# Fast-FIR convolution kernel: PSUM split into two pools with seeded accumulation, merged strided prep operations, and a rearranged per-node schedule

A Trainium2 kernel in Tile, reviewed for correctness before it was run.

## The reference

~~~python
import numpy as np
def setup_inputs():
    B, S, D, K = 8, 4096, 512, 8
    return {
        "x": np.random.randn(B, S, D).astype(np.float32),
        "kernel": np.random.randn(K, D, D).astype(np.float32),
    }
def reference(x, kernel):
    B, S, D = x.shape
    K = kernel.shape[0]
    out = np.zeros_like(x)
    for k in range(K):
        if k == 0:
            shifted = x
        else:
            shifted = np.concatenate([np.zeros((B, k, D), dtype=np.float32), x[:, :-k, :]], axis=1)
        out += np.matmul(shifted, kernel[k])
    return out.astype(np.float32)
import numpy as _np_drawn
_drawn = setup_inputs
def setup_inputs():
    _np_drawn.random.seed(254267279)
    return _drawn()
~~~

## The kernel before

This version passed the check below.

~~~python
from contextlib import ExitStack
import concourse.bass as bass
import concourse.tile as tile
from concourse import bass_utils, mybir
from concourse._compat import with_exitstack
from concourse.masks import make_identity
LO, HI, MID = 0, 1, 2
@with_exitstack
def kernel_body(
    ctx: ExitStack,
    tc: tile.TileContext,
    x: bass.AP,
    kernel: bass.AP,
    out: bass.AP,
):
    nc = tc.nc
    B, S, D = x.shape
    K = kernel.shape[0]
    P = 128
    DC = D // P
    RUN = B * S // P
    G = S // RUN
    NIT = RUN // K
    assert K == 8 and D == 512 and S % RUN == 0 and RUN % K == 0
    bf = mybir.dt.bfloat16
    f32 = mybir.dt.float32
    ADD = mybir.AluOpType.add
    SUB = mybir.AluOpType.subtract
    MUL = mybir.AluOpType.mult
    PSUM = bass.MemoryType.PSUM
    xr = x.rearrange("b (g t) d -> (b g) t d", t=RUN)
    orr = out.rearrange("b (g t) d -> (b g) t d", t=RUN)
    kr = kernel.rearrange("k (c p) d -> p c k d", p=P)
    wpool = ctx.enter_context(tc.tile_pool(name="w", bufs=1))
    spool = ctx.enter_context(tc.tile_pool(name="s", bufs=1))
    xpool = ctx.enter_context(tc.tile_pool(name="x", bufs=2))
    ppool = ctx.enter_context(tc.tile_pool(name="p", bufs=4, space=PSUM))
    ctx.enter_context(tc.manual_schedule())
    ident = spool.tile([P, P], bf, name="ident")
    make_identity(nc, ident)
    zero = spool.tile([P, D], bf, name="zero")
    nc.vector.memset(zero, 0.0)
    W = {}
    for a in (MID, LO, HI):
        for b_ in (MID, LO, HI):
            for c_ in (MID, LO, HI):
                W[a, b_, c_] = wpool.tile([P, DC, D], bf, name=f"w{a}{b_}{c_}")
    XT = spool.tile([P, K, D], bf, name="XT")
    D4 = spool.tile([P, K, D], bf, name="D4")
    D42 = spool.tile([P, K, D], bf, name="D42")
    D421 = spool.tile([P, K, D], bf, name="D421")
    D41 = spool.tile([P, 4, D], bf, name="D41")
    D2 = spool.tile([P, 5, D], bf, name="D2")
    D21 = spool.tile([P, 4, D], bf, name="D21")
    D1 = spool.tile([P, 2, D], bf, name="D1")
    def tt(o, a, b, op):
        nc.vector.tensor_tensor(out=o, in0=a, in1=b, op=op)
    for _ in range(4):
        pw = ppool.tile([P, 2, D], f32, name="pp")
        for h in range(2):
            nc.tensor.matmul(pw[:, h], lhsT=ident, rhs=zero, start=True, stop=True)
    def load_x(i, h):
        xin = xpool.tile([P, 4, D], bf, name="xin")
        if i >= 0:
            nc.gpsimd.dma_start(out=xin, in_=xr[:, K * i + 4 * h:K * i + 4 * h + 4, :])
        else:
            nc.vector.memset(xin, 0.0)
            for b in range(B):
                nc.gpsimd.dma_start(
                    out=xin[b * G + 1:(b + 1) * G],
                    in_=xr[b * G:(b + 1) * G - 1, RUN - 8 + 4 * h:RUN - 4 + 4 * h, :])
        return xin
    def transpose_x(xin, h):
        nc.sync.dma_start_transpose(
            out=XT[:, 4 * h:4 * h + 4, :].rearrange("p j (c m) -> p (j c) m", m=P),
            in_=xin.rearrange("p j d -> p (j d)"))
    def prep_m():
        tt(D1[:, 0], XT[:, 7], XT[:, 0], SUB)
        tt(D1[:, 1], XT[:, 0], XT[:, 1], SUB)
        tt(D2[:, 0:2], XT[:, 6:8], XT[:, 0:2], ADD)
        tt(D2[:, 2:4], XT[:, 0:2], XT[:, 2:4], ADD)
    def prep_d27():
        tt(D2[:, 4], XT[:, 5], XT[:, 7], ADD)
    def prep_d21():
        tt(D21[:, 0], D2[:, 4], D2[:, 0], SUB)
        tt(D21[:, 1:4], D2[:, 0:3], D2[:, 1:4], SUB)
    def prep_d4(h):
        a, b = (XT[:, 4:8], XT[:, 0:4]) if h == LO else (XT[:, 0:4], XT[:, 4:8])
        tt(D4[:, 4 * h:4 * h + 4], a, b, ADD)
    def prep_d41_d42(h):
        if h == LO:
            tt(D41[:, 0], D4[:, 7], D4[:, 0], SUB)
            tt(D41[:, 1], D4[:, 0], D4[:, 1], SUB)
            tt(D42[:, 0:2], D4[:, 6:8], D4[:, 0:2], ADD)
            tt(D42[:, 2:4], D4[:, 0:2], D4[:, 2:4], ADD)
        else:
            tt(D41[:, 2:4], D4[:, 3:5], D4[:, 4:6], SUB)
            tt(D42[:, 4:8], D4[:, 2:6], D4[:, 4:8], ADD)
    def prep_d421(h):
        if h == LO:
            tt(D421[:, 0], D42[:, 7], D42[:, 0], SUB)
            tt(D421[:, 1:4], D42[:, 0:3], D42[:, 1:4], SUB)
        else:
            tt(D421[:, 4:8], D42[:, 3:7], D42[:, 4:8], SUB)
    xi = [load_x(-1, 0), load_x(-1, 1)]
    for h in range(2):
        transpose_x(xi[h], h)
    tt(D4[:, 5:8], XT[:, 1:4], XT[:, 5:8], ADD)
    tt(D42[:, 7], D4[:, 5], D4[:, 7], ADD)
    tt(D2[:, 4], XT[:, 5], XT[:, 7], ADD)
    xi = [load_x(0, 0), load_x(0, 1)]
    transpose_x(xi[0], 0)
    prep_m()
    prep_d4(LO)
    prep_d21()
    prep_d41_d42(LO)
    transpose_x(xi[1], 1)
    prep_d4(HI)
    xi = [load_x(1, 0), load_x(1, 1)]
    with tc.tile_pool(name="wt", bufs=1) as tp:
        for c in range(DC):
            halves = []
            for h in range(2):
                wt = tp.tile([P, 4, D], f32, name="wt", bufs=3)
                nc.sync.dma_start(out=wt, in_=kr[:, c, 4 * h:4 * h + 4, :])
                halves.append(wt)
            mid4 = tp.tile([P, 4, D], f32, name="mid4")
            tt(mid4, halves[0], halves[1], SUB)
            for a, A in ((MID, mid4), (LO, halves[1]), (HI, halves[0])):
                mid2 = tp.tile([P, 2, D], f32, name="mid2", bufs=2)
                tt(mid2, A[:, 0:2], A[:, 2:4], SUB)
                for b_, V in ((MID, mid2), (LO, A[:, 2:4]), (HI, A[:, 0:2])):
                    tt(W[a, b_, MID][:, c], V[:, 0], V[:, 1], ADD)
                    nc.scalar.copy(out=W[a, b_, LO][:, c], in_=V[:, 1])
                    nc.scalar.mul(out=W[a, b_, HI][:, c], in_=V[:, 0], mul=-1.0)
    mpool = ctx.enter_context(tc.tile_pool(name="m", bufs=3))
    cpool = ctx.enter_context(tc.tile_pool(name="c", bufs=2))
    ypool = ctx.enter_context(tc.tile_pool(name="y", bufs=4))
    def product(bank, comp, w, start):
        for c in range(DC):
            nc.tensor.matmul(bank, lhsT=comp[:, c * P:(c + 1) * P], rhs=w[:, c, :],
                             start=start and c == 0, stop=c == DC - 1,
                             skip_group_check=True)
    class Node:
        pass
    def streams(a):
        if a == MID:
            return (XT[:, 0], [D1[:, 0], D1[:, 1]], [D2[:, 0], D2[:, 2]],
                    [D21[:, j] for j in range(4)])
        o = 4 * a
        return (D4[:, o], [D41[:, 2 * a], D41[:, 2 * a + 1]], [D42[:, o], D42[:, o + 2]],
                [D421[:, o + j] for j in range(4)])
    def node_u(i, a):
        n = Node()
        n.i, n.a, n.s = i, a, streams(a)
        n.q = ppool.tile([P, 2, D], f32, name="pp")
        product(n.q[:, 1], n.s[0], W[a, MID, MID], True)
        nc.scalar.copy(out=n.q[:, 0], in_=n.q[:, 1])
        return n
    def node_a(n):
        product(n.q[:, 0], n.s[1][0], W[n.a, MID, LO], False)
        product(n.q[:, 1], n.s[1][1], W[n.a, MID, HI], False)
        n.ts = cpool.tile([P, 2, D], f32, name="ts")
        nc.scalar.copy(out=n.ts, in_=n.q)
        n.p = {}
    def node_v(n, b_):
        n.p[b_] = p = ppool.tile([P, 2, D], f32, name="pp")
        product(p[:, 1], n.s[2][b_], W[n.a, b_, MID], True)
        tt(p, p[:, 1:2].to_broadcast([P, 2, D]), n.ts, ADD if b_ == LO else SUB)
    ms = {}
    def node_l(n, b_, j):
        product(n.p[b_][:, j], n.s[3][2 * b_ + j], W[n.a, b_, j], False)
    def node_e(n, b_):
        p = n.p[b_]
        if n.a == MID:
            ms[b_] = mpool.tile([P, 2, D], f32, name="ms")
            nc.scalar.copy(out=ms[b_], in_=p)
        else:
            y = ypool.tile([P, 2, D], f32, name="y")
            tt(y, p, ms[b_], ADD if n.a == LO else SUB)
            t0 = K * n.i + 4 * n.a + 2 * b_
            nc.sync.dma_start(out=orr[:, t0:t0 + 2, :], in_=y)
    order = [(i, a) for i in range(NIT) for a in (MID, LO, HI)]
    nodes = [node_u(*order[0])]
    node_a(nodes[0])
    node_v(nodes[0], 0)
    node_v(nodes[0], 1)
    nodes.append(node_u(*order[1]))
    for k, (i, a) in enumerate(order):
        cur = nodes[k]
        nxt = nodes[k + 1] if k + 1 < len(order) else None
        last = i + 1 == NIT
        if a == MID and not last:
            transpose_x(xi[0], 0)
        node_l(cur, 0, LO)
        node_l(cur, 0, HI)
        node_e(cur, 0)
        if nxt:
            node_a(nxt)
        if a == MID:
            prep_d421(LO)
        elif not last and a == LO:
            prep_m()
            prep_d4(LO)
        elif not last:
            prep_d21()
            prep_d41_d42(LO)
        if nxt:
            node_v(nxt, 0)
            node_v(nxt, 1)
        if a == MID:
            prep_d41_d42(HI)
            prep_d27()
        elif a == LO:
            prep_d421(HI)
        elif not last:
            prep_d4(HI)
        node_l(cur, 1, LO)
        if k + 2 < len(order):
            nodes.append(node_u(*order[k + 2]))
        node_l(cur, 1, HI)
        node_e(cur, 1)
        if a == LO and not last:
            transpose_x(xi[1], 1)
            if i + 2 < NIT:
                xi = [load_x(i + 2, 0), load_x(i + 2, 1)]
_INS = ['x', 'kernel']
_OUTS = [((8, 4096, 512), 'float32')]
def kernel(**inputs):
    import numpy as _np
    import concourse.bacc as _bacc
    import concourse.tile as _tile
    from concourse import mybir as _mybir
    from concourse.bass_utils import run_bass_kernel_spmd as _run
    nc = _bacc.Bacc("TRN2", target_bir_lowering=False, num_devices=1)
    arrays, args = {}, []
    for name in _INS:
        a = _np.ascontiguousarray(inputs[name])
        if a.dtype.kind in "iu":
            a = a.astype(_np.int64)
        arrays[f"in_{name}_dram"] = a
        args.append(nc.dram_tensor(f"in_{name}_dram", a.shape, _mybir.dt.from_np(a.dtype), kind="ExternalInput").ap())
    for i, (shape, dtype) in enumerate(_OUTS):
        dt = _mybir.dt.from_np(_np.dtype(dtype))
        args.append(nc.dram_tensor(f"out_{i}_dram", shape, dt, kind="ExternalOutput").ap())
    with _tile.TileContext(nc) as tc:
        kernel_body(tc, *args)
    r = _run(nc, [arrays], core_ids=[0])
    got = tuple(r.results[0][f"out_{i}_dram"] for i in range(len(_OUTS)))
    return got[0]
~~~

## The change

The change shortens the critical chain of each node. The second-level term is accumulated in its own PSUM tile `qq`, and `node_seed` copies it into the product banks so that `node_v` accumulates on top; VectorE then adds only one half-width difference `dts`. The small VectorE prep operations are merged through strided and reversed views (`pairs`, `7::-7`, `7:0:-6`), with D2 laid out from the wrap element upward. The prep calls and ScalarE evacuations are rearranged around the matmuls to balance the engines.

~~~diff
--- before.py
+++ after.py
@@ -33,9 +33,10 @@
     kr = kernel.rearrange("k (c p) d -> p c k d", p=P)
     wpool = ctx.enter_context(tc.tile_pool(name="w", bufs=1))
     spool = ctx.enter_context(tc.tile_pool(name="s", bufs=1))
     xpool = ctx.enter_context(tc.tile_pool(name="x", bufs=2))
-    ppool = ctx.enter_context(tc.tile_pool(name="p", bufs=4, space=PSUM))
+    ppool = ctx.enter_context(tc.tile_pool(name="p", bufs=3, space=PSUM))
+    qpool = ctx.enter_context(tc.tile_pool(name="q", bufs=1, space=PSUM))
     ctx.enter_context(tc.manual_schedule())
     ident = spool.tile([P, P], bf, name="ident")
     make_identity(nc, ident)
     zero = spool.tile([P, D], bf, name="zero")
@@ -54,10 +55,10 @@
     D21 = spool.tile([P, 4, D], bf, name="D21")
     D1 = spool.tile([P, 2, D], bf, name="D1")
     def tt(o, a, b, op):
         nc.vector.tensor_tensor(out=o, in0=a, in1=b, op=op)
-    for _ in range(4):
-        pw = ppool.tile([P, 2, D], f32, name="pp")
+    for k in range(4):
+        pw = ppool.tile([P, 2, D], f32, name="pp") if k else qpool.tile([P, 2, D], f32, name="qq")
         for h in range(2):
             nc.tensor.matmul(pw[:, h], lhsT=ident, rhs=zero, start=True, stop=True)
     def load_x(i, h):
         xin = xpool.tile([P, 4, D], bf, name="xin")
@@ -73,48 +74,49 @@
     def transpose_x(xin, h):
         nc.sync.dma_start_transpose(
             out=XT[:, 4 * h:4 * h + 4, :].rearrange("p j (c m) -> p (j c) m", m=P),
             in_=xin.rearrange("p j d -> p (j d)"))
+    def pairs(z):
+        return z.rearrange("p (a b) d -> p a (b d)", b=2)
     def prep_m():
-        tt(D1[:, 0], XT[:, 7], XT[:, 0], SUB)
-        tt(D1[:, 1], XT[:, 0], XT[:, 1], SUB)
-        tt(D2[:, 0:2], XT[:, 6:8], XT[:, 0:2], ADD)
-        tt(D2[:, 2:4], XT[:, 0:2], XT[:, 2:4], ADD)
+        tt(D1[:, 0:2], XT[:, 7::-7], XT[:, 0:2], SUB)
+        tt(pairs(D2[:, 1:5]), pairs(XT)[:, 3::-3], pairs(XT)[:, 0:2], ADD)
     def prep_d27():
-        tt(D2[:, 4], XT[:, 5], XT[:, 7], ADD)
+        tt(D2[:, 0], XT[:, 5], XT[:, 7], ADD)
     def prep_d21():
-        tt(D21[:, 0], D2[:, 4], D2[:, 0], SUB)
-        tt(D21[:, 1:4], D2[:, 0:3], D2[:, 1:4], SUB)
+        tt(D21[:, 0:4], D2[:, 0:4], D2[:, 1:5], SUB)
     def prep_d4(h):
         a, b = (XT[:, 4:8], XT[:, 0:4]) if h == LO else (XT[:, 0:4], XT[:, 4:8])
         tt(D4[:, 4 * h:4 * h + 4], a, b, ADD)
-    def prep_d41_d42(h):
+    def prep_d41(h):
         if h == LO:
-            tt(D41[:, 0], D4[:, 7], D4[:, 0], SUB)
-            tt(D41[:, 1], D4[:, 0], D4[:, 1], SUB)
-            tt(D42[:, 0:2], D4[:, 6:8], D4[:, 0:2], ADD)
-            tt(D42[:, 2:4], D4[:, 0:2], D4[:, 2:4], ADD)
+            tt(D41[:, 0:2], D4[:, 7::-7], D4[:, 0:2], SUB)
         else:
             tt(D41[:, 2:4], D4[:, 3:5], D4[:, 4:6], SUB)
+    def prep_d42(h):
+        if h == LO:
+            tt(pairs(D42)[:, 0:2], pairs(D4)[:, 3::-3], pairs(D4)[:, 0:2], ADD)
+        else:
             tt(D42[:, 4:8], D4[:, 2:6], D4[:, 4:8], ADD)
     def prep_d421(h):
         if h == LO:
-            tt(D421[:, 0], D42[:, 7], D42[:, 0], SUB)
-            tt(D421[:, 1:4], D42[:, 0:3], D42[:, 1:4], SUB)
+            tt(D421[:, 0:4:2], D42[:, 7:0:-6], D42[:, 0:4:2], SUB)
+            tt(D421[:, 1:4:2], D42[:, 0:4:2], D42[:, 1:4:2], SUB)
         else:
             tt(D421[:, 4:8], D42[:, 3:7], D42[:, 4:8], SUB)
     xi = [load_x(-1, 0), load_x(-1, 1)]
     for h in range(2):
         transpose_x(xi[h], h)
     tt(D4[:, 5:8], XT[:, 1:4], XT[:, 5:8], ADD)
     tt(D42[:, 7], D4[:, 5], D4[:, 7], ADD)
-    tt(D2[:, 4], XT[:, 5], XT[:, 7], ADD)
+    prep_d27()
     xi = [load_x(0, 0), load_x(0, 1)]
     transpose_x(xi[0], 0)
     prep_m()
     prep_d4(LO)
     prep_d21()
-    prep_d41_d42(LO)
+    prep_d41(LO)
+    prep_d42(LO)
     transpose_x(xi[1], 1)
     prep_d4(HI)
     xi = [load_x(1, 0), load_x(1, 1)]
     with tc.tile_pool(name="wt", bufs=1) as tp:
@@ -144,30 +146,37 @@
     class Node:
         pass
     def streams(a):
         if a == MID:
-            return (XT[:, 0], [D1[:, 0], D1[:, 1]], [D2[:, 0], D2[:, 2]],
+            return (XT[:, 0], [D1[:, 0], D1[:, 1]], [D2[:, 1], D2[:, 3]],
                     [D21[:, j] for j in range(4)])
         o = 4 * a
         return (D4[:, o], [D41[:, 2 * a], D41[:, 2 * a + 1]], [D42[:, o], D42[:, o + 2]],
                 [D421[:, o + j] for j in range(4)])
-    def node_u(i, a):
+    def node_a1(i, a):
         n = Node()
         n.i, n.a, n.s = i, a, streams(a)
-        n.q = ppool.tile([P, 2, D], f32, name="pp")
-        product(n.q[:, 1], n.s[0], W[a, MID, MID], True)
-        nc.scalar.copy(out=n.q[:, 0], in_=n.q[:, 1])
+        n.q = qpool.tile([P, 2, D], f32, name="qq")
+        product(n.q[:, 1], n.s[1][1], W[a, MID, HI], True)
+        nc.scalar.mul(out=n.q[:, 0], in_=n.q[:, 1], mul=-1.0)
+        n.p = {}
         return n
-    def node_a(n):
+    def node_a0u(n):
         product(n.q[:, 0], n.s[1][0], W[n.a, MID, LO], False)
-        product(n.q[:, 1], n.s[1][1], W[n.a, MID, HI], False)
-        n.ts = cpool.tile([P, 2, D], f32, name="ts")
-        nc.scalar.copy(out=n.ts, in_=n.q)
-        n.p = {}
+        product(n.q[:, 1], n.s[0], W[n.a, MID, MID], False)
+    def node_seed(n):
+        for b_ in range(2):
+            n.p[b_] = ppool.tile([P, 2, D], f32, name="pp")
+            if b_ == LO:
+                nc.scalar.copy(out=n.p[b_][:, 1], in_=n.q[:, 1])
+            else:
+                nc.scalar.mul(out=n.p[b_][:, 1], in_=n.q[:, 1], mul=-1.0)
+        n.dts = cpool.tile([P, D], f32, name="dts")
+        nc.scalar.copy(out=n.dts, in_=n.q[:, 0])
     def node_v(n, b_):
-        n.p[b_] = p = ppool.tile([P, 2, D], f32, name="pp")
-        product(p[:, 1], n.s[2][b_], W[n.a, b_, MID], True)
-        tt(p, p[:, 1:2].to_broadcast([P, 2, D]), n.ts, ADD if b_ == LO else SUB)
+        p = n.p[b_]
+        product(p[:, 1], n.s[2][b_], W[n.a, b_, MID], False)
+        tt(p[:, 0], p[:, 1], n.dts, ADD if b_ == LO else SUB)
     ms = {}
     def node_l(n, b_, j):
         product(n.p[b_][:, j], n.s[3][2 * b_ + j], W[n.a, b_, j], False)
     def node_e(n, b_):
@@ -180,46 +189,52 @@
             tt(y, p, ms[b_], ADD if n.a == LO else SUB)
             t0 = K * n.i + 4 * n.a + 2 * b_
             nc.sync.dma_start(out=orr[:, t0:t0 + 2, :], in_=y)
     order = [(i, a) for i in range(NIT) for a in (MID, LO, HI)]
-    nodes = [node_u(*order[0])]
-    node_a(nodes[0])
+    nodes = [node_a1(*order[0])]
+    node_a0u(nodes[0])
+    node_seed(nodes[0])
     node_v(nodes[0], 0)
     node_v(nodes[0], 1)
-    nodes.append(node_u(*order[1]))
+    nodes.append(node_a1(*order[1]))
     for k, (i, a) in enumerate(order):
         cur = nodes[k]
         nxt = nodes[k + 1] if k + 1 < len(order) else None
         last = i + 1 == NIT
         if a == MID and not last:
             transpose_x(xi[0], 0)
         node_l(cur, 0, LO)
         node_l(cur, 0, HI)
+        if nxt:
+            node_a0u(nxt)
+        node_l(cur, 1, LO)
+        if cur.a == MID and nxt:
+            node_seed(nxt)
         node_e(cur, 0)
-        if nxt:
-            node_a(nxt)
+        if cur.a != MID and nxt:
+            node_seed(nxt)
         if a == MID:
-            prep_d421(LO)
-        elif not last and a == LO:
-            prep_m()
-            prep_d4(LO)
+            prep_d41(HI)
+            prep_d42(HI)
+            prep_d27()
+        elif a == LO:
+            if not last:
+                prep_m()
+            prep_d421(HI)
         elif not last:
+            prep_d41(LO)
+            prep_d42(LO)
             prep_d21()
-            prep_d41_d42(LO)
         if nxt:
             node_v(nxt, 0)
             node_v(nxt, 1)
         if a == MID:
-            prep_d41_d42(HI)
-            prep_d27()
-        elif a == LO:
-            prep_d421(HI)
+            prep_d421(LO)
         elif not last:
-            prep_d4(HI)
-        node_l(cur, 1, LO)
+            prep_d4(LO if a == LO else HI)
+        node_l(cur, 1, HI)
         if k + 2 < len(order):
-            nodes.append(node_u(*order[k + 2]))
-        node_l(cur, 1, HI)
+            nodes.append(node_a1(*order[k + 2]))
         node_e(cur, 1)
         if a == LO and not last:
             transpose_x(xi[1], 1)
             if i + 2 < NIT:
~~~

## The check

The check is the build for the chip, then a run in the instruction-level simulator with its race detector on. The run must end, and the outputs must be finite and agree with the reference within bounds. The ways it can end:

A. it passes
B. a data race: two accesses to the same memory (SBUF, PSUM or DRAM) that nothing orders, a PSUM bank conflict among them
C. a semaphore race: a wait that different increments can meet, or an increment or clear that is not ordered with a wait and can change what the wait sees
D. deadlock or hang: instructions wait on each other for ever, whether the build finds the cycle, the simulator stops, or the run times out
E. NaN or inf turns up in an output or on the way
F. wrong values: finite, but they differ from the reference by more than the check allows
G. a read of memory that was never written or still holds another tile's data, or an access out of bounds
H. the build refuses the kernel: no space, an operand or instruction that the hardware rules do not allow, or a check of the builder such as low-precision accumulation
I. the chip stops the program with an error

## The review, before the run

**Algebra of the new seeding.** `node_a1` puts A1 in `q[:,1]` and -A1 in `q[:,0]`. `node_a0u` makes them u+A1 and A0-A1. The seed is ±(u+A1) and `dts` is A0-A1. After `node_v`, `p[:,1]` = V±(u+A1) and `p[:,0]` = V±(u+A0), the same as before the change. Safe.

**PSUM bits.** Each `[P, D]` f32 half is one 2 KiB bank. The warm-up loop writes one `qq` and three `pp` tiles, so all 8 banks get their written-bits set over 512 columns. The only later `start=True` is on `q[:,1]`, and it covers the whole bank. Matmuls onto ScalarE or VectorE seeds therefore add. The Trainium skill's PSUM page says engine writes leave the bits alone, which this relies on. Safe.

**Views.** `XT[:, 7::-7]` gives 7,0. `pairs(XT)[:, 3::-3]` gives 6:8 and 0:2. `D42[:, 7:0:-6]` gives 7,1, paired with 0,2. D2 now holds offset -1 at index 0, and `streams` uses `D2[:, 1]` and `D2[:, 3]`. All match the old operands, provided negative steps are accepted.

**q slot.** `qpool` has one buffer. `node_a1` for k+2 follows the last reads of k+1's `qq` in `node_seed`. Safe.

**pp slots.** There are three. On LO and HI, `node_e(cur, 0)` frees one before `node_seed(nxt)`, so the peak is three. On MID, `node_seed(nxt)` comes before `node_e(cur, 0)`. The current p0 and p1 plus the next p0 fill all three. The write to the next p1 needs the current p0 released, and its last reader is the later ScalarE copy into `ms`. If `manual_schedule` holds ScalarE strictly to written order, this is a build-time deadlock. If a ready copy may pass a write that has no slot, it resolves. This is the main rival outcome.

**In-place rings across blocks.** XT, D4 and D42 carry the previous block in their upper entries, and D2 in `D2[:, 0]`, so the written order is the meaning.
- `prep_d4(LO)` runs at LO before `transpose_x(xi[1], 1)`, so it sees old XT[4:8]. Fine.
- `prep_d41(LO)` and `prep_d42(LO)` run at HI before `prep_d4(HI)`, so they see old D4[6:8]. Fine.
- `prep_d27` runs at MID, after the previous HI's `prep_d21`. Fine.
- `prep_d421(HI)` runs at LO, before D42[0:4] changes. Fine.
- `prep_d421(LO)` is not fine. It computes D421[0] = D42[7] - D42[0], where D42[7] must be x₋₁+x₋₃+x₋₅+x₋₇, the previous block's entry.

The old MID step called `prep_d421(LO)` first and wrote D42[4:8] afterwards. The new MID step calls `prep_d42(HI)`, which is `tt(D42[:, 4:8], D4[:, 2:6], D4[:, 4:8], ADD)`, ahead of the `node_v` pair, and `prep_d421(LO)` after it. D4[4:8] already holds block i, so D42[7] becomes x₁+x₃+x₅+x₇ of block i. The prologue's `tt(D42[:, 7], D4[:, 5], D4[:, 7], ADD)` becomes a dead store: it is overwritten before any read.

Tile orders these accesses exactly as written, so no race is reported. All memory is initialised and nothing is NaN.

**Size of the error.** D421[0] feeds `node_l(cur, 0, LO)` of the LO node with `W[LO, LO, LO]`, which is tap 7. The result lands in output row 8i. The error is (D42[7] of block i minus that of block i-1)·W7: variance about 8·512, deviation about 64. The reference row has deviation sqrt(8·512) = 64. One row in eight is wrong by its own magnitude, far beyond bf16 noise.

**Least trusted place:** the MID branch, `prep_d42(HI)` before `prep_d421(LO)`. Second is the MID hoist of `node_seed`.

A 3%, B 2%, C 1%, D 29%, E 1%, F 58%, G 2%, H 3%, I 1%

Forecast: F

## The result

The version deadlocked.

~~~text
DeadlockException: Deadlock detected!
Tile xin_488 (needed by I-489, InstDMACopy from kernel.py::66) is waiting for a slot of tag 'xin' (without tag= or offset=, a tile's tag is its name) of pool 'x' (bufs=2); all of that tag's slots are held by xin_166, xin_486.
Tile pp_396 (needed by I-397, InstActivation from kernel.py::172) is waiting for a slot of tag 'pp' (without tag= or offset=, a tile's tag is its name) of pool 'p' (bufs=3); all of that tag's slots are held by pp_351, pp_353, pp_394.
If the tiles on a line above must be live at the same time, raise bufs= for their tag or give some of them another tag.
  line 261, in kernel: with _tile.TileContext(nc) as tc:
~~~

## The repair

A later version passed the same check. Against the failing version:

~~~diff
--- before.py
+++ after.py
@@ -207,15 +207,12 @@
         if nxt:
             node_a0u(nxt)
         node_l(cur, 1, LO)
-        if cur.a == MID and nxt:
-            node_seed(nxt)
         node_e(cur, 0)
-        if cur.a != MID and nxt:
+        if nxt:
             node_seed(nxt)
         if a == MID:
+            prep_d421(LO)
             prep_d41(HI)
-            prep_d42(HI)
-            prep_d27()
         elif a == LO:
             if not last:
                 prep_m()
@@ -228,7 +225,8 @@
             node_v(nxt, 0)
             node_v(nxt, 1)
         if a == MID:
-            prep_d421(LO)
+            prep_d42(HI)
+            prep_d27()
         elif not last:
             prep_d4(LO if a == LO else HI)
         node_l(cur, 1, HI)
~~~

## Which parts matter

Each of these was run through the same check:

- only the part of the repair at lines 210 to 218 (from `if cur.a == MID and nxt:`) of the failing version: read memory that it had not written, or went out of bounds ("RuntimeError: Attempt to read data for sbuf tensor D42_108 (id: 37) accessed memory that's uninitialized")
- only the part of the repair at lines 231 to 231 (from `prep_d421(LO)`) of the failing version: deadlocked, as before

## Why

The cause is the pair of lines in the MID step that puts the next node's seeding ahead of the current node's evacuation:

`if cur.a == MID and nxt:` / `node_seed(nxt)`, followed by `node_e(cur, 0)`.

**Slots.** `ppool` has `bufs=3`. A `[P, 2, D]` f32 tile takes two PSUM banks, so three `pp` tiles and one `qq` tile fill all eight banks. On a MID trip, `cur` already holds two `pp` tiles, and `node_seed(nxt)` first-writes two more. Four are live before `node_e(cur, 0)` is reached.

**Counting to the numbers printed.** Take the pair pp_351 and pp_353 as the prologue's `node_seed(nodes[0])`, with tiles and instructions numbered in one sequence.
- 354 is the second seed, and 355–356 are `dts` and its copy.
- 357–366 are the two `node_v` calls.
- 367–372 are `node_a1(*order[1])`.
- In trip k = 0, 373 is the transpose, 374–381 two `node_l`, 382–389 `node_a0u(nxt)`, and 390–393 `node_l(cur, 1, LO)`.
- pp_394 is then the next node's first seed tile with copy 395. pp_396 is its second, written by I-397.

I-397 is the `nc.scalar.mul(out=n.p[b_][:, 1], ...)` at line 172. The fit is exact, so the stop is in the first MID trip.

**Waiter and holder.** I-397 comes first in code order. Continuing the count, 398–399 are `dts`, and 400–401 are `ms` and its copy in `node_e(cur, 0)`. That copy, at 401, is the last reader of pp_351. Both instructions are on `nc.scalar`. I-397 needs a slot that only 401 can free, and 401 stands behind I-397. pp_353 is freed later still (copy 428), and pp_394 only in trip k = 1.

The copy had its products (374–381) ahead of it, so only ScalarE's written order held it back. The message therefore shows that under `tc.manual_schedule()` that order was kept.

**The xin line is a consequence.** Counting on, trip k = 1 ends with transpose 485, then xin_486 with I-487, and xin_488 with I-489, which is `load_x(2, 1)`. `load_x(1, 0)` was released by the transpose in trip 0. xin_166 must then be `load_x(1, 1)`, whose reader is transpose 485. That transpose overwrites XT[4:8], which stuck work still reads, and on the sync queue it stands behind output DMAs that depend on the stuck chain.

**What the repair does.** Moving `node_e(cur, 0)` before `node_seed(nxt)` for every node frees pp_351's slot first, so the peak is three. This is a cure. Raising `bufs=`, as the message suggests, has no banks left to use.

The part runs agree. Lines 210–218 alone get past the build. They then fail on D42 because that part deletes the only `prep_d42(HI)`, whose replacement is in the other part. D42[4:7] is then never written, and `node_v` of the HI node reads it. That failure comes from splitting the repair. Line 231 alone deadlocks as before.

**A second fault.** The other moved lines concern values. The failing version runs `prep_d42(HI)` before `prep_d421(LO)`, so D421[0] uses the current block's D42[7] instead of the previous block's. The repair restores the older order, with `prep_d421(LO)` first. These VectorE lines touch no `pp` tile and have no bearing on the deadlock. Moving `prep_d27()` looks neutral in itself; it only had to land in one of the two places.

**Not settled.** No run applied the seed reordering alone. By reading, that would build and then give wrong values (not run).

## On a chip

The build stops, so no program reaches a chip. If the same order were issued with semaphore waits it would hang: the Trainium skill's PSUM page describes the ScalarE queue as strict FIFO, and the freeing copy sits behind the waiting seed on that queue. The D42 order, by the code alone, would also give wrong values on a chip.

## The review in hindsight

The review found the deadlock exactly. It counted three slots, named the current p0 as the tile that must be released, and named the later ScalarE copy into `ms` as its last reader. It gave D only 29% and chose F.

The sentence "If a ready copy may pass a write that has no slot, it resolves." is sound as a conditional; the step that went wrong was to leave that scheduling question unanswered and still rank F above D. The code leaned one way: `ctx.enter_context(tc.manual_schedule())` covers every instruction of the body, and both the seed and the freeing copy are `nc.scalar` calls, the seed written first. On an engine that keeps its order, the copy cannot pass.

Stage order also counted. A slot deadlock is found at build, before any output is compared, so a real value fault could only come first if the deadlock were ruled out.

The value fault, `prep_d42(HI)` ahead of `prep_d421(LO)`, holds up on reading, and the repair undoes that order. No run printed here shows it: the failing version and the line 231 part stopped at the build, and the part that got past the build has no `prep_d42(HI)` and stopped on an uninitialised read.

## What to carry to other kernels

When a change cuts the buffers of a pool and moves allocations earlier, count the live tiles at each first write in code order. For a full pool, find the instruction that frees a slot: if it is written later on the same engine as the waiting write, under a manual schedule, expect a deadlock. When two faults are found, forecast the one the earlier stage reports, since slot deadlocks stop the build before any value is compared.
